# A change to a kernel

A Trainium2 kernel in raw Bass. Each change is traced through the code before it is run; then its result is given, and at the end why.

## The inputs

From the reference program:

~~~python
D_MODEL = 2048
BATCH = 1
SEQ = 256
DEPTH = 1
EPS = 1e-6
BLOCK = 128
NEG_INF = -1e30
MLA_HEADS = 8
MLA_NOPE = 128
MLA_ROPE = 64
MLA_V = 128
MLA_Q_RANK = 512
MLA_KV_RANK = 256
MLA_QK = MLA_NOPE + MLA_ROPE
ROPE_THETA = 10000.0
SWA_HEADS = 16
SWA_KV_HEADS = 2
SWA_HD = 64
SWA_GROUP = SWA_HEADS // SWA_KV_HEADS
WINDOW = 128
N_BUCKETS = 32
MAX_DISTANCE = 128
PEER_HEADS = 8
PEER_NKEYS = 128
PEER_N = PEER_NKEYS * PEER_NKEYS
PEER_DQ = 256
PEER_TOPK = 16
PEER_CHUNK = 64
MLA_OUT = MLA_HEADS * MLA_V
SWA_OUT = SWA_HEADS * SWA_HD
MIX_WIDTH = MLA_OUT + SWA_OUT
IN_SPLITS = (MLA_Q_RANK, MLA_KV_RANK, MLA_ROPE, SWA_HEADS * SWA_HD, SWA_KV_HEADS * SWA_HD, SWA_KV_HEADS * SWA_HD)
IN_COLS = sum(IN_SPLITS)
GRID_W = 64
DA_HEADS = 4
DA_HEAD_DIM = 128
DA_WIDTH = DA_HEADS * 2 * DA_HEAD_DIM
Q_BLOCK = 128
NA_HEADS = 8
NA_HEAD_DIM = 128
NA_WIDTH = NA_HEADS * NA_HEAD_DIM
NA_KH_MAX = 8
NA_KW = 16
D_FF = 4 * D_MODEL
N_BRANCHES = 2
IN_COLS_2 = sum(IN_SPLITS_2)
def setup_inputs(seed=0):
    out = dict(first_inputs(seed))
    for name, value in second_inputs(seed + 1).items():
        if name != "x":
            out[name + "_2"] = value
    return out
def setup_inputs(seed=0):
    import zlib
    import numpy as np
    out = dict(_drawn_inputs(seed))
    spreads = {}
    factors = {'swa_sinks': 2.759, 'lam_k1_2': 64.0, 'na_rpb_2': 4.796, 'lam_k2_2': 3.724}
    for name, (base, spread) in spreads.items():
        noise = np.random.default_rng([zlib.crc32(name.encode()), seed]).standard_normal(out[name].shape)
        drawn = base * np.exp(spread * noise) if base else spread * noise
        out[name] = __import__('jax').numpy.asarray(drawn.astype(out[name].dtype))
    for name, factor in factors.items():
        out[name] = (out[name] * factor).astype(out[name].dtype)
    return out
~~~

## The kernel

This version passes the check below. Parts that the changes do not touch are left out, as marked.

~~~python
import numpy as np
NPIECE = 1024
def threshold_rows():
    import math
    thr = [float(b) for b in range(17)]
    for j in range(1, 16):
        thr.append(float(math.ceil(16.0 * 8.0 ** (j / 16.0) - 1e-9)))
    thr[0] = -3.0e38
    return np.array(thr, np.float32)
def constants():
    p = np.arange(128)
    c = np.zeros((128, 882), np.float32)
# ... lines 13 to 30 left out
def build(nc, D, out):
# ... lines 32 to 39 left out
    NR, NH, NST = 5, 3, 1080
    with ExitStack() as ctx:
# ... lines 42 to 44 left out
        def sem(name):
            if name not in sems:
                sems[name] = ctx.enter_context(nc.semaphore(name))
            return sems[name]
        raw = sb("raw", [128, NR, NPIECE])
        whi = sb("whi", [128, NH, NPIECE], f32r)
        wlo = sb("wlo", [128, NH, NPIECE], f32r)
        AA = sb("AA", [128, 16, 2, 256], f32r)
        AH, AL = AA[:, :, 0, :], AA[:, :, 1, :]
# ... lines 54 to 66 left out
        PS = ctx.enter_context(nc.psum_tensor("PS", [128, 8, 512], f32))
        banks = [PS[:, i, :] for i in range(8)]
# ... lines 69 to 79 left out
        def hl(buf, k0=0):
            return lambda kt, n: buf[:, k0 + kt:k0 + kt + n, :]
        def odd(buf):
            return lambda kt, n: buf[:, (4, 14)[kt // 2]:(4, 14)[kt // 2] + n, :]
# ... lines 84 to 160 left out
        for s in range(9):
            if s == 0:
                for c in range(4):
                    plan("w_up", c, 1)
                    plan("w_up", 4 + c, 1)
                plan("w_up", 8, 8)
            elif s < 8:
                plan("w_up", 16 * s, 16)
# ... lines 169 to 175 stand in the diff
            def go(step, *a):
                if step in steps:
                    steps[step](*a)
            def up(engine, name):
                count[name] = count.get(name, 0) + 1
                latest[engine] = (sem(name), count[name])
                return latest[engine]
# ... lines 183 to 193 left out
            def fresh(engine, *toks):
                need = {}
                for s, v in flat(toks):
                    if v > max(passed.get((engine, s.name), 0), need.get(s.name, (s, 0))[1]):
                        need[s.name] = (s, v)
                for name, (s, v) in need.items():
                    passed[engine, name] = v
                return list(need.values())
# ... lines 202 to 215 left out
            def step(n_idle=1):
                for g in list(tasks):
                    if next(g, 1) == 1:
                        tasks.remove(g)
                for _ in range(n_idle):
                    if idle and next(idle[0], 1) == 1:
                        idle.pop(0)
            def take(slots):
                while not slots.free:
                    step()
                return slots.free.pop(0)
            def wait_for(slots):
                while not slots.free:
                    yield
                return slots.free.pop(0)
            def finish_tasks():
                while tasks:
                    step(0)
            def finish_idle():
                while idle:
                    step()
                finish_tasks()
            def pipelined(units, depth, at_once=1, every=1):
                active, n = [], 0
                units = list(units)
                while units or active:
                    n += 1
                    for _ in range(min(at_once, len(units), depth - len(active)) if n % every == 0 else 0):
                        active.append(units.pop(0))
# ... lines 245 to 252 left out
            def lend_banks():
                for _ in range(2):
# ... lines 255 to 264 left out
            def ensure_split(i):
                while n_split[0] <= min(i, len(order) - 1):
                    n = n_split[0]
                    while n_load[0] <= min(n + NR - 1, len(order) - 1):
# ... lines 269 to 271 left out
                    up("ACT", "hi_split")
                    up("DVE", "lo_split")
                    n_split[0] += 1
            def piece(name, k, ahead=NH - 1):
                n = at[0]
                assert order[n] == (name, k), (order[n], name, k)
                ensure_split(n + ahead)
                at[0] += 1
                return n, fresh("PE", (s_lo, n + 1))
            def used_up():
                last = up("PE", "piece_used")
                if at[0] < len(order):
                    ensure_split(at[0] + NH - 2)
                return last
            def gemm(name, first, kts, lh, ll, ltok, step_idle=1, hold=0, mid=False, lead=LEAD):
                pair, free = take(accs)
                b = [banks[2 * pair], banks[2 * pair + 1]]
                n = kts // 2
                for c in range(n):
                    while len(ltok) < (min(c + lead, n) if c >= hold else c + 1):
                        step(0)
                    i, low = piece(name, first + c)
                    high = fresh("PE", (s_hi, i + 1))
                    if mid:
                        go("mm", i, b, c, n, lh, ll, high, low, fresh("PE", ltok[c], free), (0,))
                        step(step_idle)
                        go("mm", i, b, c, n, lh, ll, [], [], [], (1,))
                    else:
                        go("mm", i, b, c, n, lh, ll, high, low, fresh("PE", ltok[c], free))
                    last = used_up()
                    if c < n - 1:
                        step(step_idle)
                return pair, b, last
            def gemm_rows(name, first, kts, lh, ll, ltok, after):
                pair, free = take(accs)
                b = [banks[2 * pair], banks[2 * pair + 1]]
                n = kts // 2
                for c in range(n - 3):
                    while len(ltok) < min(c + LEAD, n):
                        step(0)
                    i, low = piece(name, first + c)
                    go("mm", i, b, c, n, lh, ll, fresh("PE", (s_hi, i + 1)), low, fresh("PE", ltok[c], free))
                    used_up()
                    step()
                while len(ltok) < n:
                    step(0)
                held = [(piece(name, first + c, n - 1 - c), c) for c in range(n - 3, n)]
                for t in range(2):
                    go("mm_rows", [(i, c, split if t == 0 else []) for (i, split), c in held], t, b, n, lh, ll,
# ... lines 321 to 323 left out
                    else:
                        for _ in held:
                            last = up("PE", "piece_used")
                        if at[0] < len(order):
                            ensure_split(at[0])
                    after(t, b, last)
# ... lines 330 to 345 stand in the diff
            def transposed(srcs, bank, *toks):
                go("transpose", srcs, bank, fresh("PE", toks))
                return up("PE", "transposed")
            def trans_split(src, kts, hi, lo, gcol, toks, free, done, pause=True):
                for k0 in range(0, kts, 2):
                    bank, bfree = yield from wait_for(misc)
# ... lines 352 to 359 left out
                    low = up("DVE", "x_lo")
                    misc.give(bank, low)
                    done.append(low)
# ... lines 363 to 374 left out
            def late_stat(ssp, F, toks, delay):
                ss, r, box = stat(2), stat(2), []
                def later():
                    for _ in range(delay):
# ... lines 379 to 383 left out
            def late_squares(src, junk, F, toks, delay):
                ss, r, box = stat(2), stat(2), []
                def later():
                    for _ in range(delay):
# ... lines 388 to 393 left out
            def turned_rows(ready, hi, lo, g0, free, done):
                for j in range(4):
                    while len(ready) <= j:
                        yield
                    yield from trans_split(lambda kt, t: R[:, t, 512 * j + 128 * kt:512 * j + 128 * kt + 128], 4,
                                           lambda kt, m: hi(4 * j + kt, m), lambda kt, m: lo(4 * j + kt, m),
                                           lambda kt: GC[:, g0 + 4 * j + kt:g0 + 4 * j + kt + 1], ready[j], free, done)
            def head_norm(x, U, L, mul, toks, box):
                while len(halves.free) < 2:
                    yield
                t1 = [f for _, f in halves.free]
# ... lines 405 to 430 left out
            def attend(scores, U, nk, scale, sink, pslots, blocks, pv, finish, combine=None, per_head=None, added=None):
# ... lines 432 to 435 left out
                if added is None:
# ... lines 437 to 439 left out
                    go("row_exp", banks[bank], U, nk, ps, nm, sm, scale, per_head, fresh("ACT", t1, pfree))
# ... lines 441 to 487 left out
            BD = stat(128)
# ... lines 489 to 499 left out
            go("consts", fresh("PE", t_id), fresh("ACT", t_gc), fresh("DVE", t_gc))
            CS = stat(128).rearrange("p (c t j) -> p c t j", c=2, t=2)
            t_rope, t_steps = [], []
            def rope_angles():
                while len(halves.free) < 2:
                    yield
                free = [halves.free.pop(0) for _ in range(2)]
                go("angles", stat(2), fresh("DVE", t_pos, t_freq, [f for _, f in free]))
# ... lines 508 to 514 left out
                for half, _ in free:
                    halves.give(half, t_rope)
            nA = []
            tasks.append(turned_rows(t_x, hl(AH), hl(AL), 0, None, nA))
# ... lines 519 to 530 left out
            def bias_gen():
# ... lines 532 to 551 left out
                while len(rows.free) < 2 or len(halves.free) < 2 or None in pair_free:
                    yield
                load_sel(0, [f for _, f in rows.free])
                load_sel(1, [f for _, f in halves.free])
                while len(mla_scored) < 2:
# ... lines 557 to 561 left out
                for n in range(8):
                    looked[n], bfree = yield from wait_for(misc)
                    go("bias_mm", looked[n], n % 2, BD[:, 0:64], fresh("PE", t2[n], t_steps, bfree))
# ... lines 565 to 573 left out
            while not nA:
                step(0)
            ensure_split(0)
            pair, b, last = gemm("w_in_a", 0, 16, AH, AL, nA, lead=2)
            go("consts", fresh("PE", t_c), fresh("ACT", t_c), fresh("DVE", t_c))
# ... lines 579 to 582 left out
            tasks.append(trans_split(lambda kt, t: qlat[:, t, 128 * kt:128 * kt + 128], 4, hl(BH), hl(BL),
                                     lambda kt: GC[:, 16 + kt:17 + kt], te, None, nQ))
# ... lines 585 to 590 left out
            pair, b, last = gemm("w_in_a", 8, 16, AH, AL, nA, 2)
            te = evac2(pair, b, last, lambda t: swa_k[:, t, :], x_read, r=rx)
            nKV = []
            tasks.append(trans_split(lambda kt, t: swa_k[:, t, 128 * kt:128 * kt + 128], 2, hl(BH, 4), hl(BL, 4),
                                     lambda kt: GC[:, 20 + kt:21 + kt], te, None, nKV))
# ... lines 596 to 617 left out
            i, split = piece("w_in_b", 0)
# ... lines 619 to 637 left out
            step()
# ... lines 639 to 653 left out
            def swa_queries(j):
                pair, b, last = gemm("w_in_a", 16 + 8 * j, 16, AH, AL, nA)
# ... lines 656 to 690 left out
            def rope_alone(*args):
                while len(halves.free) < 2:
                    yield
                f = [f for _, f in halves.free]
                a = rope(*args[:-1], [args[-1], f])
                halves.free[:] = [(h, [a]) for h, _ in halves.free]
                return a
            def q_nope(ts, te, j):
# ... lines 699 to 701 left out
                while not a_free:
                    yield
                yield from trans_split(lambda kt, t: ts[:, t, 128 * kt:128 * kt + 128], 4, hl(AH, 4 * j), hl(AL, 4 * j),
                                       lambda kt: GC[:, 88:89], te, a_free, qt_done)
                qrows.give(ts, t_ssq, latest["PE"])
            def q_rope(ts, te, j):
# ... lines 708 to 718 left out
                while not a_free:
                    yield
                yield from trans_split(lambda kt, t: ts[:, t, 128 * kt:128 * kt + 128], 4, hl(AH, 8), hl(AL, 8),
                                       None, tr, a_free, qt_done)
                qrows.give(ts, latest["PE"])
            def q_scale():
                while len(t_ssq) < 6:
# ... lines 726 to 729 left out
            def k_nope(ts, te, j):
                h = slice(4 * j, 4 * j + 4)
# ... lines 732 to 736 left out
                while len(t_ssk) < 6:
# ... lines 738 to 748 left out
                yield from trans_split(lambda kt, t: ts[:, t, 128 * kt:128 * kt + 128], 4, hl(BH, 6 + 4 * j),
                                       hl(BL, 6 + 4 * j), lambda kt: GC[:, 89:90], tn, None, kt_done)
                krows.give(ts, latest["PE"])
            def k_rope():
                while not t_rk:
# ... lines 754 to 761 left out
                for d, hi, lo, free_d in ((1, odd(BH), odd(BL), kv_free), (0, hl(AH, 12), hl(AL, 12), a_free)):
# ... lines 763 to 768 left out
                    while not free_d:
                        yield
                    yield from trans_split(lambda kt, t: ts[:, t, 128 * kt:128 * kt + 128], 4, hi, lo, None, tr, free_d,
# ... lines 772 to 774 left out
            def keys(j):
# ... lines 776 to 779 left out
                step()
            def values(j):
                pair, b, last = gemm("w_kv_b", 2 + j, 2, BH[:, 4:6, :], BL[:, 4:6, :], nKV)
                t_v.extend(evac2(pair, b, last, lambda t: VM[:, t, 512 * j:512 * j + 512], x_read, t_kv, r=r_kv))
                step()
                return last
            def queries(j):
# ... lines 787 to 790 left out
                step()
# ... lines 792 to 800 left out
            def pairs_freed():
                for pair, slots, n in ((0, krows, 2), (1, qrows, 3), (2, prows, 1)):
                    while len(slots.free) < n or (pair == 2 and len(kt_done) < 8):
                        yield
                    pair_free[pair] = [[f for _, f in slots.free], pair_free[0]]
# ... lines 806 to 814 left out
            while len(qt_done) < 6 or len(kt_done) < 8 or not t_rq:
# ... lines 816 to 918 left out
            def sub_scores(c):
                i, split = piece("sub_keys", c)
                for q4 in range(2):
                    for t in range(2):
                        bank, bfree = take(misc)
                        end = q4 == 1 and t == 1
# ... lines 925 to 1083 left out
            while len(wB.get(0, ())) < 4:
                step()
# ... lines 1086 to 1088 left out
            for sc in range(16):
# ... lines 1090 to 1094 left out
                for j in range(4):
                    pair, b, last = gemm("peer_v", 16 * sc + 4 * j, 8, AH[:, o:o + 8, :], AL[:, o:o + 8, :], wB[sc])
# ... lines 1097 to 1114 left out
            def lam_sum(start=everything):
                for _ in range(3):
# ... lines 1117 to 1127 left out
            def qk_post(pair, b, last, name, dst, j, turn, mul):
                ts, free = take(rows)
                te = evac2(pair, b, last, lambda t: ts[:, t, :], free, t_r3, r=r3)
                def later():
                    yield
                    tt = te
                    while not t_lam:
# ... lines 1135 to 1199 left out
            def heads_normed():
# ... lines 1201 to 1215 left out
                yield from trans_split(lambda kt, t: QA[:, kt, 128 * t:128 * t + 128], 8, hl(AH, 0), hl(AL, 0),
                                       lambda kt: GC[:, 86 + kt % 2:87 + kt % 2], tt, everything, nBa)
            def branch_b():
                yield from pipelined([na_unit(h) for h in range(8)], 2)
                yield from trans_split(lambda kt, t: QN[:, kt, 128 * t:128 * t + 128], 8, hl(AH, 8), hl(AL, 8),
# ... lines 1221 to 1235 left out
            while not da_over:
                step()
# ... lines 1238 to 1250 left out
            def mixed(j, tok):
                yield
                yield from trans_split(lambda kt, t: gate[j][:, t, 128 * kt:128 * kt + 128], 4, hl(BH, 4 * j), hl(BL, 4 * j),
                                       None, tok, gates_read, nC)
            for j in range(4):
                pair, b, last = gemm("w_branch_a", 4 * j, 8, AH[:, 0:8, :], AL[:, 0:8, :], nBa)
# ... lines 1257 to 1259 left out
                pair, b, last = gemm("w_branch_b", 4 * j, 8, AH[:, 8:16, :], AL[:, 8:16, :], nBb)
# ... lines 1261 to 1276 left out
            def weigh(j, ty, t_gw, ssy):
                c = slice(512 * j, 512 * j + 512)
# ... lines 1279 to 1284 left out
            def mix_residual(r, tr, toks, lastR, ready, done):
                turned = []
                def split(j):
                    for k0, bank, tk in turned[j]:
# ... lines 1289 to 1292 left out
                        go("x_split", bank, AH[:, k0:k0 + 2, :], AL[:, k0:k0 + 2, :], g, wa, wv)
                        done.append(up("DVE", "x_lo"))
                        misc.give(bank, done[-1])
                for j in range(4):
                    a = []
                    for t in range(2):
                        go("post_add", t, slice(512 * j, 512 * j + 512), r, Y, fresh("DVE", tr, toks, lastR))
# ... lines 1300 to 1313 left out
            def mlp_squares(ready, turned):
                while len(turned) < 8:
# ... lines 1316 to 1327 left out
            def weighed_rows(j):
                c = slice(512 * j, 512 * j + 512)
# ... lines 1330 to 1337 left out
            for j in range(4):
# ... lines 1339 to 1342 left out
                else:
                    part, t_part = norm_part(ssy[:, :, 0:3], 2048, t_sq)
                    pair, b, last = gemm_rows("w_out_2", 8 * j, 16, BH, BL, nC, weighed_rows(j))
# ... lines 1346 to 1378 left out
            def up_proj(s):
                groups = [[0, 1], [2], [3]] if s == 0 else [[4 * s + q] for q in range(4)]
                for units in groups:
                    gemm_wide("w_up", units, AA, nA, up_post)
# ... lines 1383 to 1386 left out
            def end_rows(t, b, last):
                c = slice(1536, 2048)
# ... lines 1389 to 1401 left out
            def add_rows(t, chunks, toks):
                for j in chunks:
                    go("post_add", t, slice(512 * j, 512 * j + 512), r_end, ends if j == 3 else Y,
# ... lines 1405 to 1408 left out
            for s in range(9):
# ... lines 1410 to 1416 left out
                for j in range(4):
                    if d == 7 and j == 3:
                        part, t_part = norm_part(ssy[:, :, 0:3], 2048, t_sq[-6:])
                        gemm_rows("w_down", 16 * d + 4 * j, 8, BH[:, o:o + 8, :], BL[:, o:o + 8, :], wB[d], end_rows)
                        continue
                    pair, b, last = gemm("w_down", 16 * d + 4 * j, 8, BH[:, o:o + 8, :], BL[:, o:o + 8, :], wB[d])
                    c = slice(512 * j, 512 * j + 512)
# ... lines 1424 to 1434 left out
            go("end", fresh("SP", stored, g_written, list(a_written.values())))
        def tensor_program(e):
            def mm(outp, l, r, start, stop):
                return e.matmul(outp, l, r, start=start, stop=stop)
            def consts(wpe, wact=(), wdve=()):
                for mark in wpe:
                    e.wait_ge(*mark)
            def gemm_piece(i, b, c, n, lh, ll, high, low, free, kks=(0, 1)):
                s = i % NH
                for mark in free:
                    e.wait_ge(*mark)
                for mark in high:
                    e.wait_ge(*mark)
                for kk in kks:
                    kt = 2 * c + kk
                    w = slice(512 * kk, 512 * kk + 512)
# ... lines 1451 to 1457 stand in the diff
                    kt = 2 * c + kk
                    w = slice(512 * kk, 512 * kk + 512)
                    for t in range(2):
                        a = slice(128 * t, 128 * t + 128)
                        last = mm(b[t][:, :], lh[:, kt, a], wlo[:, s, w], False, kt == 2 * n - 1)
                if kks[-1] == 1:
                    last.then_inc(s_used, 1)
            def gemm_rows(held, t, b, n, lh, ll, free):
                for mark in free:
                    e.wait_ge(*mark)
                a = slice(128 * t, 128 * t + 128)
                for i, c, split in held:
                    s = i % NH
                    for mark in split:
                        e.wait_ge(*mark)
                    for kk in range(2):
# ... lines 1474 to 1505 stand in the diff
                for n, s in enumerate(srcs):
                    last = e.transpose(banks[bank][:, 128 * n:128 * n + 128], s, ident)
                last.then_inc(sem("transposed"), 1)
            def bias_mm(bank, slot, BD, ready):
                for mark in ready:
                    e.wait_ge(*mark)
                for k in range(8):
                    last = mm(banks[bank][:, 64 * k:64 * k + 64], OH[slot][:, k, :], BD, True, True)
                last.then_inc(sem("bias_looked_up"), 1)
            def kpe_mm(i, bank, split, free):
                s = i % NH
                for mark in free:
                    e.wait_ge(*mark)
                for mark in split:
                    e.wait_ge(*mark)
                o = banks[bank][0:64, 0:256]
# ... lines 1522 to 1529 stand in the diff
                    e.wait_ge(*mark)
                for t in range(2):
                    last = e.transpose(banks[bank][:, 64 * t:64 * t + 64], half[0:64, 128 * t:128 * t + 128],
                                       ident[0:64, 0:64])
                last.then_inc(sem("kpe_turned"), 1)
            def swa_scores(bank, t, h0, U, nk, ready):
                for mark in ready:
                    e.wait_ge(*mark)
                for u in range(U):
                    h = h0 + u
                    last = mm(banks[bank][:, u * nk:(u + 1) * nk], qswT[:, h // 2, 128 * t:128 * t + 128],
                              kswT[:, 2 * (h // 8) + h % 2, 0:nk], True, True)
                last.then_inc(sem("scores"), 1)
            def swa_pv(bank, pt, h0, U, nk, ready):
                for mark in ready:
                    e.wait_ge(*mark)
                for u in range(U):
                    kvh = h0 // 8
                    for kb in range(nk // 128):
                        last = mm(banks[bank][:, 64 * u:64 * u + 64], pt[:, u * nk + 128 * kb:u * nk + 128 * kb + 128],
                                  swa_k[:, kb, 384 + 64 * kvh:448 + 64 * kvh], kb == 0, kb == nk // 128 - 1)
                last.then_inc(sem("weighed"), 1)
            def mla_scores(bank, t, h0, U, nk, ready):
                for mark in ready:
                    e.wait_ge(*mark)
                a = slice(128 * t, 128 * t + 128)
                for u in range(U):
                    h = h0 + u
                    n = min(256, 512 - u * nk)
                    o = banks[bank][:, u * nk:u * nk + n]
                    for i, (ql, kl) in enumerate(((AH, BH), (AH, BL), (AL, BH))):
                        mm(o, ql[:, h, a], kl[:, 6 + h, 0:n], i == 0, False)
                    kh, kl, q = (BH, BL, (4, 5, 14, 15)[h // 2]) if h % 2 else (AH, AL, 12 + h // 2)
                    for ql, kk in ((AH, kh), (AH, kl), (AL, kh)):
                        mm(o, ql[:, 8 + h // 2, a], kk[:, q, 0:n], False, False)
                    last = mm(banks[bank][:, u * nk + 128 * t:u * nk + 128 * t + 128], ident, causal, False, True)
                last.then_inc(sem("scores"), 1)
            def mla_pv(bank, pt, h0, U, nk, ready):
                for mark in ready:
                    e.wait_ge(*mark)
                for u in range(U):
                    v0 = 128 * (h0 + u)
                    for kb in range(nk // 128):
                        last = mm(banks[bank][:, 128 * u:128 * u + 128],
# ... lines 1574 to 1576 left out
            def sub_scores(i, c, q4, t, bank, end, split, ready):
                s = i % NH
                for mark in ready:
                    e.wait_ge(*mark)
                for mark in split:
                    e.wait_ge(*mark)
                for m in range(4):
                    hp = 8 * c + 4 * q4 + m
                    w = slice(128 * (4 * q4 + m), 128 * (4 * q4 + m) + 128)
# ... lines 1586 to 1593 stand in the diff
                    e.wait_ge(*mark)
                for c in range(2):
                    last = mm(banks[bank][:, 256 * c:256 * c + 256], QA[:, 2 * h + c, 128 * t:128 * t + 128],
                              KA[:, 2 * h + c, :], True, True)
                last.then_inc(sem("scores"), 1)
            def da_pv(bank, pt, h, ready):
                for mark in ready:
                    e.wait_ge(*mark)
                for kb in range(2):
                    last = mm(banks[bank][:, 0:256], pt[:, 128 * kb:128 * kb + 128],
                              VA[:, kb, 256 * h:256 * h + 256], kb == 0, kb == 1)
                last.then_inc(sem("weighed"), 1)
            def na_scores(bank, h, ready):
                for mark in ready:
                    e.wait_ge(*mark)
                for t in range(2):
                    last = mm(banks[bank][:, 256 * t:256 * t + 256], QN[:, h, 128 * t:128 * t + 128], KN[:, h, :], True, True)
                last.then_inc(sem("scores"), 1)
            def na_pv(bank, pt, h, ready):
                for mark in ready:
                    e.wait_ge(*mark)
                for t in range(2):
                    for kb in range(2):
                        last = mm(banks[bank][:, 128 * t:128 * t + 128],
# ... lines 1618 to 1624 stand in the diff
        def scalar_program(e):
            def act(o, x, func, name, **kw):
                e.activation(o, x, func, **kw).then_inc(sem(name), 1)
            def consts(wpe, wact, wdve):
                for mark in wact:
                    e.wait_ge(*mark)
            def prime(s):
                e.wait_ge(sem("prime"), 1)
                e.activation(s[:, 1:2], s[:, 0:1], ACT.Copy)
# ... lines 1634 to 1640 stand in the diff
                for mark in landed:
                    e.wait_ge(*mark)
                act(Y[:, 0, c], R[:, 0, c], ACT.Square, "x_square_a", accum_out=ssx[:, 0, j:j + 1])
            def x_split(bank, hi, lo, g, ready, _):
                for mark in ready:
                    e.wait_ge(*mark)
                b = banks[bank][:, :].rearrange("p (k n) -> p k n", k=2)
# ... lines 1648 to 1652 left out
            def row_squares(s0, s1, j0, j1, ss, F, r, ready, _, __):
# ... lines 1654 to 1664 left out
            def evac2(b, d0, d1, r, ready, _):
# ... lines 1666 to 1680 left out
            def copy_pt(pt, bank, blocks, ready):
                for mark in ready:
                    e.wait_ge(*mark)
                act(PTb[:, pt, 0:128 * blocks], banks[bank][:, 0:128 * blocks], ACT.Copy, "pt_a")
# ... lines 1685 to 1690 left out
            def scaled_cols(dst, bank, g, ready):
                for mark in ready:
                    e.wait_ge(*mark)
                act(dst, banks[bank][:, :].rearrange("p (k n) -> p k n", k=2), ACT.Copy,
                    "k_cols" if g == 91 else "q_cols", scale=GC[:, g:g + 1])
            def kpe_out(half, bank, ready):
                for mark in ready:
                    e.wait_ge(*mark)
                act(half[0:64, 0:256], banks[bank][0:64, 0:256], ACT.Copy, "kpe_out")
            def kpe_in(bank, r, ready):
                for mark in ready:
                    e.wait_ge(*mark)
                e.activation(kpe[:, 0, :], banks[bank][:, 0:64], ACT.Copy, scale=r[:, 0:1])
                act(kpe[:, 1, :], banks[bank][:, 64:128], ACT.Copy, "kpe_in", scale=r[:, 1:2])
# ... lines 1705 to 1712 left out
            def residual_square(j, ssr, ready):
                c = slice(512 * j, 512 * j + 512)
# ... lines 1715 to 1722 left out
            def q_hi(u, qi, ready):
                for mark in ready:
                    e.wait_ge(*mark)
                act(AH[:, 2 * u:2 * u + 2, :], qsum[qi].rearrange("p (m n) -> p m n", m=2), ACT.Copy, "q_hi")
            def sub_out(c, q4, t, bank, r, ready):
# ... lines 1728 to 1730 left out
                act(SC[:, t, h0:h0 + 4, :], banks[bank][:, :].rearrange("p (h n) -> p h n", h=4), ACT.Copy, "sub_out",
# ... lines 1732 to 1737 left out
            def r2_row(bank, ready):
                for mark in ready:
                    e.wait_ge(*mark)
                act(r2row, banks[bank][:, 0:256], ACT.Copy, "r2_row")
# ... lines 1742 to 1749 left out
            def expert_split(sc, k0, ready, _):
# ... lines 1751 to 1753 left out
                act(AH[:, o:o + 2, :], glt[sc % 2][:, 256 * k0:256 * k0 + 512].rearrange("p (k n) -> p k n", k=2),
# ... lines 1755 to 1759 left out
            def cols(dst, bank, mul, ready):
                for mark in ready:
                    e.wait_ge(*mark)
                act(dst, banks[bank][:, :].rearrange("p (k n) -> p k n", k=2), ACT.Copy, "cols", scale=mul)
            def da_out(bank, h, t, ready):
                for mark in ready:
                    e.wait_ge(*mark)
                act(QA[:, 2 * h:2 * h + 2, 128 * t:128 * t + 128],
                    banks[bank][:, 0:256].rearrange("p (c n) -> p c n", c=2), ACT.Copy, "da_out")
# ... lines 1769 to 1785 left out
            walk({"prime": prime, "consts": consts, "split": split, "x_square": x_square, "x_split": x_split, "row_squares": row_squares,
# ... lines 1787 to 1794 left out
        def vector_program(e):
# ... lines 1796 to 1818 left out
                    e.wait_ge(s_vec, at[0])
                    last = e.scalar_tensor_tensor(out=y, in0=a, scalar=5.0, in1=y, op0=ALU.add, op1=ALU.mult)
                    if scale == first:
                        then(last)
                return last
            def consts(wpe, wact, wdve):
                for mark in wdve:
# ... lines 1826 to 1831 stand in the diff
                for mark in landed:
                    e.wait_ge(*mark)
                e.tensor_tensor_reduce(out=Y[:, 1, c], in0=R[:, 1, c], in1=R[:, 1, c], scale=1.0, scalar=0.0, op0=ALU.mult,
                                       op1=ALU.add, accum_out=ssx[:, 1, j:j + 1]).then_inc(sem("x_square_v"), 1)
            def norm_stat(ssp, ss, F, r, ready):
                for mark in ready:
# ... lines 1838 to 1851 left out
            def row_squares(s0, s1, j0, j1, ss, F, r, _, ready, other):
# ... lines 1853 to 1860 left out
            def x_split(bank, hi, lo, g, _, ready):
                for mark in ready:
                    e.wait_ge(*mark)
                b = banks[bank][:, :].rearrange("p (k n) -> p k n", k=2)
# ... lines 1865 to 1899 left out
            def evac2(b, d0, d1, r, _, ready):
# ... lines 1901 to 1906 left out
            def row_max(bank, U, nk, m, nm, sink, scale, per_head, ready):
                for mark in ready:
                    e.wait_ge(*mark)
                then(e.tensor_reduce(m, banks[bank][:, 0:U * nk].rearrange("p (u k) -> p u k", u=U), AX.X, ALU.max))
# ... lines 1911 to 1919 left out
            def biased_max(bank, U, nk, added, ps, m, nm, sink, ready):
                for mark in ready:
                    e.wait_ge(*mark)
                for u in range(U):
                    o, x = [v[:, u * nk:(u + 1) * nk].rearrange("p (s k) -> p s k", s=nk // 128) for v in (ps, banks[bank])]
# ... lines 1925 to 1943 left out
            def copy_pt(pt, bank, blocks, ready):
                for mark in ready:
                    e.wait_ge(*mark)
                e.tensor_copy(PTb[:, pt, 0:128 * blocks], banks[bank][:, 0:128 * blocks]).then_inc(sem("pt_v"), 1)
# ... lines 1948 to 1964 left out
            def bias_mask(bank, pair, c, ready):
# ... lines 1966 to 1968 left out
                bv = banks[bank][:, :].rearrange("p (k g h) -> p h g k", k=8, g=4)
# ... lines 1970 to 2010 left out
            def swa_out(bank, t, h0, U, ri, ready):
                for mark in ready:
                    e.wait_ge(*mark)
                e.tensor_tensor(heads(OS[:, t, :], 16)[:, h0:h0 + U, :], heads(banks[bank][:, 0:64 * U], U),
                                ri.unsqueeze(2).to_broadcast([128, U, 64]), ALU.mult).then_inc(sem("swa_out"), 1)
            def mla_out(bank, t, h0, U, ri, ready):
                for mark in ready:
                    e.wait_ge(*mark)
                e.tensor_tensor(heads(OM[:, t, :], 8)[:, h0:h0 + U, :], heads(banks[bank][:, 0:128 * U], U),
# ... lines 2020 to 2054 left out
            def residual(b, j, ready):
                c = slice(512 * j, 512 * j + 512)
# ... lines 2057 to 2061 left out
            def scaled_residual(b, j, r, ready):
                c = slice(512 * j, 512 * j + 512)
# ... lines 2064 to 2078 left out
            def q_lo(u, qi, ready):
                for mark in ready:
                    e.wait_ge(*mark)
                k = slice(2 * u, 2 * u + 2)
                e.tensor_tensor(AL[:, k, :], qsum[qi].rearrange("p (m n) -> p m n", m=2), bf(AH[:, k, :]),
# ... lines 2084 to 2122 left out
            def rank_halves(hs, ready):
                for mark in ready:
                    e.wait_ge(*mark)
                s = slice(16 * hs.start, 16 * hs.stop)
# ... lines 2127 to 2150 left out
            def expert_ids(t, hs, ready):
                for mark in ready:
                    e.wait_ge(*mark)
                s = slice(16 * hs.start, 16 * hs.stop)
# ... lines 2155 to 2185 left out
            def expert_split(sc, k0, _, ready):
# ... lines 2187 to 2189 left out
                e.tensor_tensor(AL[:, o:o + 2, :], glt[sc % 2][:, 256 * k0:256 * k0 + 512].rearrange("p (k n) -> p k n", k=2),
                                bf(AH[:, o:o + 2, :]), ALU.subtract).then_inc(sem("expert_lo"), 1)
# ... lines 2192 to 2220 left out
            def na_out(bank, h, ri, ready):
                for mark in ready:
                    e.wait_ge(*mark)
                e.tensor_tensor(QN[:, h, :].rearrange("p (t n) -> p t n", t=2),
                                banks[bank][:, 0:256].rearrange("p (t n) -> p t n", t=2),
# ... lines 2226 to 2319 left out
        def gpsimd_program(e):
            def prime(s):
                e.memset(s, 1.0).then_inc(sem("prime"), 1)
            def load_inputs(BD):
                e.dma_start(GC[:, :], D["gain_cols"]).then_inc(sem("gain_cols_landed"), 16)
                e.dma_start(POS[:, :], D["pos"]).then_inc(sem("pos_landed"), 16)
                e.dma_start(C[:, 834:882], D["consts"][:, 834:882]).then_inc(sem("freq_landed"), 16)
# ... lines 2327 to 2374 left out
        def sync_program(e):
            def load_inputs(_):
                e.dma_start(ident, D["consts"][:, 0:128]).then_inc(sem("ident_landed"), 16)
# ... lines 2378 to 2380 left out
            def load_consts():
                e.dma_start(C[:, 128:834], D["consts"][:, 128:834]).then_inc(sem("consts_landed"), 16)
            def load_piece(m):
                name, k = order[m]
                if m >= NR:
                    e.wait_ge(s_lo, m - NR + 1)
# ... lines 2387 to 2402 left out
            def end(landed):
# ... lines 2404 to 2410 left out
        def _(e):
            sync_program(nc.sync)
        @block.gpsimd
        def _(e):
            gpsimd_program(nc.gpsimd)
        @block.scalar
        def _(e):
            scalar_program(nc.scalar)
        @block.vector
        def _(e):
            vector_program(nc.vector)
        @block.tensor
        def _(e):
# ... lines 2424 to 2443 left out
    I = {k: np.asarray(v) for k, v in inputs.items()}
# ... lines 2445 to 2505 left out
~~~

## The check

Each version is built for the chip and then run in the instruction-level simulator with its race detector on. The run must end, and the outputs must be finite and agree with the reference within bounds. A version can fail by a data race, a semaphore race, a deadlock, NaN or inf, wrong values, a read of memory that it has not written, or a refusal by the build. The simulator fills memory that was never written with NaN and refuses most reads of bytes that still belong to an earlier tile.

## Change 1, to the kernel above

~~~diff
--- before.py
+++ after.py
@@ -169,7 +169,8 @@
             if s >= 1:
                 plan("w_down", 16 * (s - 1), 16)
         s_raw = [sem(f"raw_landed{i}") for i in range(NR)]
-        s_hi, s_lo, s_used = sem("hi_split"), sem("lo_split"), sem("piece_used")
+        s_hi, s_lo = sem("hi_split"), sem("lo_split")
+        s_hi_used, s_used = sem("piece_hi_used"), sem("piece_used")
         s_vec = sem("vector_step")
         def walk(steps):
             count, latest, passed = {}, {}, {}
@@ -330,16 +331,21 @@
                 return pair, b, last
             def gemm_wide(name, units, both, toks, post, lead=2):
                 taken = [take(accs) for _ in units]
-                for c in range(4):
-                    while len(toks) < min(2 * c + lead, 8):
+                at_once = 2 if len(units) == 1 else 1
+                for c0 in range(0, 4, at_once):
+                    while len(toks) < min(2 * (c0 + at_once - 1) + lead, 8):
                         step(0)
                     for n, (u, (pair, free)) in enumerate(zip(units, taken)):
-                        i, low = piece(name, 4 * u + c)
-                        high = fresh("PE", (s_hi, i + 1))
-                        b = [banks[2 * pair], banks[2 * pair + 1]]
-                        go("mm_wide", i, b, c, both, high, low, fresh("PE", toks[2 * c:2 * c + 2], free))
+                        held = []
+                        for c in range(c0, c0 + at_once):
+                            i, low = piece(name, 4 * u + c, NH - 1 - (c - c0))
+                            held.append((i, c, fresh("PE", (s_hi, i + 1)), low, fresh("PE", toks[2 * c:2 * c + 2], free)))
+                        go("mm_wide", held, [banks[2 * pair], banks[2 * pair + 1]], both)
+                        for _ in held[1:]:
+                            last = up("PE", "piece_used")
+                            step()
                         last = used_up()
-                        if c == 3:
+                        if held[-1][1] == 3:
                             post(u, pair, last)
                         elif n < len(units):
                             step()
@@ -1451,7 +1457,9 @@
                     for t in range(2):
                         a = slice(128 * t, 128 * t + 128)
                         mm(b[t][:, :], lh[:, kt, a], whi[:, s, w], kt == 0, False)
-                        mm(b[t][:, :], ll[:, kt, a], whi[:, s, w], False, False)
+                        last = mm(b[t][:, :], ll[:, kt, a], whi[:, s, w], False, False)
+                if kks[-1] == 1:
+                    last.then_inc(s_hi_used, 1)
                 for mark in low:
                     e.wait_ge(*mark)
                 for kk in kks:
@@ -1474,32 +1482,35 @@
                         kt = 2 * c + kk
                         w = slice(512 * kk, 512 * kk + 512)
                         mm(b[t][:, :], lh[:, kt, a], whi[:, s, w], False, False)
-                        mm(b[t][:, :], lh[:, kt, a], wlo[:, s, w], False, False)
-                        last = mm(b[t][:, :], ll[:, kt, a], whi[:, s, w], False, kt == 2 * n - 1)
+                        high = mm(b[t][:, :], ll[:, kt, a], whi[:, s, w], False, False)
+                        last = mm(b[t][:, :], lh[:, kt, a], wlo[:, s, w], False, kt == 2 * n - 1)
                     if t == 1:
+                        high.then_inc(s_hi_used, 1)
                         last.then_inc(s_used, 1)
                 if t == 0:
                     last.then_inc(sem("rows_done"), 1)
-            def wide_piece(i, b, c, both, high, low, free):
-                s = i % NH
-                for mark in free:
-                    e.wait_ge(*mark)
-                for mark in high:
-                    e.wait_ge(*mark)
-                for kk in range(4):
-                    kt = 4 * c + kk
-                    x = both[:, kt, :, :].rearrange("p a n -> p (a n)")
-                    for m in range(2):
-                        w = slice(256 * kk + 128 * m, 256 * kk + 128 * m + 128)
-                        mm(b[m][:, :], whi[:, s, w], x, kt == 0, False)
-                for mark in low:
-                    e.wait_ge(*mark)
-                for kk in range(4):
-                    kt = 4 * c + kk
-                    for m in range(2):
-                        w = slice(256 * kk + 128 * m, 256 * kk + 128 * m + 128)
-                        last = mm(b[m][:, 0:256], wlo[:, s, w], both[:, kt, 0, :], False, kt == 15)
-                last.then_inc(s_used, 1)
+            def wide_pieces(held, b, both):
+                for i, c, high, low, free in held:
+                    for mark in free:
+                        e.wait_ge(*mark)
+                    for mark in high:
+                        e.wait_ge(*mark)
+                    for kk in range(4):
+                        kt = 4 * c + kk
+                        x = both[:, kt, :, :].rearrange("p a n -> p (a n)")
+                        for m in range(2):
+                            w = slice(256 * kk + 128 * m, 256 * kk + 128 * m + 128)
+                            last = mm(b[m][:, :], whi[:, i % NH, w], x, kt == 0, False)
+                    last.then_inc(s_hi_used, 1)
+                for i, c, high, low, free in held:
+                    for mark in low:
+                        e.wait_ge(*mark)
+                    for kk in range(4):
+                        kt = 4 * c + kk
+                        for m in range(2):
+                            w = slice(256 * kk + 128 * m, 256 * kk + 128 * m + 128)
+                            last = mm(b[m][:, 0:256], wlo[:, i % NH, w], both[:, kt, 0, :], False, kt == 15)
+                    last.then_inc(s_used, 1)
             def transpose(srcs, bank, ready):
                 for mark in ready:
                     e.wait_ge(*mark)
@@ -1522,8 +1533,9 @@
                 for kt in range(16):
                     w = slice(64 * kt, 64 * kt + 64)
                     mm(o, whi[:, s, w], AH[:, kt, :], kt == 0, False)
-                    mm(o, wlo[:, s, w], AH[:, kt, :], False, False)
-                    last = mm(o, whi[:, s, w], AL[:, kt, :], False, kt == 15)
+                    high = mm(o, whi[:, s, w], AL[:, kt, :], False, False)
+                    last = mm(o, wlo[:, s, w], AH[:, kt, :], False, kt == 15)
+                high.then_inc(s_hi_used, 1)
                 last.then_inc(s_used, 1)
             def kpe_turn(half, bank, ready):
                 for mark in ready:
@@ -1586,8 +1598,10 @@
                     a = slice(128 * t, 128 * t + 128)
                     o = banks[bank][:, 128 * m:128 * m + 128]
                     mm(o, AH[:, hp, a], whi[:, s, w], True, False)
-                    mm(o, AH[:, hp, a], wlo[:, s, w], False, False)
-                    last = mm(o, AL[:, hp, a], whi[:, s, w], False, True)
+                    high = mm(o, AL[:, hp, a], whi[:, s, w], False, False)
+                    last = mm(o, AH[:, hp, a], wlo[:, s, w], False, True)
+                if end:
+                    high.then_inc(s_hi_used, 1)
                 last.then_inc(s_used if end else sem("sub_scores"), 1)
             def da_scores(bank, h, t, ready):
                 for mark in ready:
@@ -1618,7 +1632,7 @@
                                   pt[:, 256 * t + 128 * kb:256 * t + 128 * kb + 128],
                                   VN[:, kb, 128 * h:128 * h + 128], kb == 0, kb == 1)
                 last.then_inc(sem("weighed"), 1)
-            walk({"consts": consts, "mm": gemm_piece, "mm_rows": gemm_rows, "mm_wide": wide_piece, "transpose": transpose, "bias_mm": bias_mm,
+            walk({"consts": consts, "mm": gemm_piece, "mm_rows": gemm_rows, "mm_wide": wide_pieces, "transpose": transpose, "bias_mm": bias_mm,
                   "kpe_mm": kpe_mm, "kpe_turn": kpe_turn, "swa_scores": swa_scores, "swa_pv": swa_pv,
                   "mla_scores": mla_scores, "mla_pv": mla_pv, "sub_scores": sub_scores,
                   "da_scores": da_scores, "da_pv": da_pv, "na_scores": na_scores, "na_pv": na_pv})
@@ -1634,7 +1648,7 @@
             def split(n):
                 e.wait_ge(s_raw[n % NR], 16 * (n // NR + 1))
                 if n >= NH:
-                    e.wait_ge(s_used, n - NH + 1)
+                    e.wait_ge(s_hi_used, n - NH + 1)
                 e.activation(whi[:, n % NH, :], raw[:, n % NR, :], ACT.Copy).then_inc(s_hi, 1)
             def x_square(j, ssx, landed, _):
                 c = slice(512 * j, 512 * j + 512)
@@ -1826,6 +1840,8 @@
                     e.wait_ge(*mark)
             def split(n):
                 e.wait_ge(s_hi, n + 1)
+                if n >= NH:
+                    e.wait_ge(s_used, n - NH + 1)
                 e.tensor_tensor(wlo[:, n % NH, :], raw[:, n % NR, :], bf(whi[:, n % NH, :]), ALU.subtract).then_inc(s_lo, 1)
             def x_square(j, ssx, _, landed):
                 c = slice(512 * j, 512 * j + 512)
~~~

### Trace

1. The hunks in order.
 - Semaphores: `s_hi_used` ("piece_hi_used") joins `s_used`.
 - `gemm_wide`: single units take two pieces per `mm_wide` call, with `NH - 1 - (c - c0)` as split lead and an extra `up("PE", "piece_used")`.
 - `gemm_piece`: the last high matmul increments `s_hi_used`.
 - `gemm_rows`, `kpe_mm`, `sub_scores`: the `wlo` matmul moves last, and the last `whi` matmul increments `s_hi_used`.
 - `wide_pieces`: all held high parts run, then all held low parts.
 - ACT `split`: the slot wait for `whi[:, n % 3]` moves from `s_used` to `s_hi_used`.
 - DVE `split`: gains a wait on `s_used` for `wlo[:, n % 3]`.

2. Does every piece increment `s_hi_used` exactly once? The PE step table lists `mm`, `mm_rows`, `mm_wide`, `kpe_mm` and `sub_scores` as the steps that read `whi`. `gemm_piece` increments under `kks[-1] == 1`, so the split call `(0,)` then `(1,)` gives one. `gemm_rows` increments only at t == 1, once per held piece. `sub_scores` increments only under `if end`, the fourth of its four calls. `kpe_mm` and each entry of `held` give one. Pieces are consumed in order, so value v means that the high reads of pieces 0..v-1 are done.

3. Does `piece_used` stay in step with the planner's `count`? For a pair, `held[1:]` has one entry, so one `up` plus one `used_up` make two, matching two `last.then_inc(s_used, 1)`. For `[0, 1]`, `at_once` is 1 and `held[1:]` is empty. The order there is c, 4 + c, as `plan` has it.

4. Are the token bounds right? With one unit and the default `lead` of 2, c0 = 0 requires min(2·1+2, 8) = 4 tokens, and slices 0:2 and 2:4 are read. With c0 = 2 it requires 8, and 4:6 and 6:8 are read. The closing test `held[-1][1] == 3` fires on the second pair. Both index sets are covered.

5. Can the pair deadlock? Take pieces n and n+1. The first `piece` calls `ensure_split(n + 2)`, the second `ensure_split(n + 1 + 1)`, the same limit. ACT split n+2 waits `s_hi_used >= n`, and DVE split n+2 waits `s_used >= n`, both met by pieces up to n-1, already on the PE queue. Split n+3 comes only with `used_up`, after `mm_wide` is emitted; it waits for n+1, which that call supplies. In `gemm_rows` the leads 2, 1, 0 reach the same last piece. No cycle appears in the printed lines.

6. Is `fresh` misused by the reordering? `low` of the first piece is computed before `high` of the second but waited later. The marks are on different semaphores, `s_lo` and `s_hi`, and the second `low` is waited after the first. No wait is dropped that an earlier instruction needed.

7. Is the accumulation intact? In `gemm_rows`, `kpe_mm` and `sub_scores` the start stays on the same first matmul, and the stop goes to the new last one. In `wide_pieces`, `kt == 0` starts each bank only at c = 0, kk = 0; the low parts of pieces 0 and 1 come later without start. The TensorE page of the Trainium skill says that matmuls start and complete in program order, so the increments on `high` cover all earlier `whi` reads.

8. The remaining slot question: who reads `whi[:, s, :]`? PE does, and so does DVE: `e.tensor_tensor(wlo[:, n % NH, :], raw[:, n % NR, :], bf(whi[:, n % NH, :]), ALU.subtract)`. ACT split n overwrites slot n % 3, which held piece n-3. So ACT must follow both the PE high reads and DVE's `lo` read of piece n-3.

9. Before the change ACT waited `s_used >= n - 2`. That increment sat on the low matmul of piece n-3, behind PE's wait `s_lo >= n - 2`, so DVE's read was covered by PE's wait. Now ACT waits `s_hi_used >= n - 2`. In `gemm_piece` that increment comes before `for mark in low`. The high part waits only for `free`, `s_hi` and tokens.

10. Concrete trip: split n = 10, slot 1, replacing piece 7. ACT waits `s_raw[0]` at 16·3 = 48 and `s_hi_used >= 8`. The latter means that PE did piece 7's high matmuls, after piece 6's low part in a plain gemm, so `s_lo >= 7`: DVE finished split 6. Split 7 on DVE needs `s_lo` to become 8, which neither of these two waits shows.

11. Does the load close it? `load_piece(10)` waits `s_lo >= 10 - 5 + 1 = 6`, meaning DVE splits 0..5 are done. Split 7 is not included. So the landed raw piece does not order the DVE read.

12. Does DVE's own order close it? DVE split 7 runs after `s_hi >= 8`, which only orders it after ACT's write of piece 7. DVE's new wait on `s_used` delays the writer of `wlo`, and if anything makes split 7 later. It adds nothing to ACT.

13. The pair makes the gap wider. For pieces n and n+1 in `wide_pieces`, both high parts and both `s_hi_used` increments precede every `low` wait of the pair. ACT split n+4 needs `s_hi_used >= n + 2`; at that point PE has only passed `s_lo` for piece n-1. DVE splits n and n+1 are both unordered by the piece semaphores; slot (n+4) % 3 is the one DVE split n+1 reads.

14. Could other traffic order it by accident? Tokens such as `x_lo` can carry DVE order through PE to ACT when they are emitted after the split. In a gemm whose tokens have all been passed, such as `gemm("w_in_a", 16 + 8 * j, 16, AH, AL, nA)` in its later pieces, or the last units of `w_up`, `fresh` returns nothing for `ltok[c]`, and `free` matters only for the first piece. What background tasks make ACT wait on DVE there lies partly in left-out lines, but it would have to happen between every consecutive pair of pieces.

15. `gemm_rows`, `kpe_mm` and `sub_scores` are not exposed: they wait `split`, an `s_lo` mark, before any `whi` matmul, so there the high increment still implies DVE's read. The exposure is in `mm` and `mm_wide`, most of the pieces.

16. Weighing: counts, bounds, accumulation and liveness hold. ACT's write of `whi` against DVE's read of the same slot three pieces earlier has lost the edge that ran through `low`. On time alone DVE is probably done first, so values could be right, but the race detector looks for an order, and the printed waits give none. The forecast is a data race on `whi` between ACT `split(n)` and DVE `split(n - 3)`; the remaining doubt is incidental ordering in unseen tasks.

Verdict before the run: it fails with a data race (chance of passing: 13 in 100).

### Result

The version failed with a data race.

~~~text
RaceCondition: Single-core race (core 0)
WRITE(whi) without proper synchronization with prior op READ(whi) which is DVE instruction #61, but this WRITE is only synchronized with DVE instructions through #59.
Prior Instruction I-8310 : DVE TensorTensor wait:S[piece_used]>=9 out=[dt.float32r@wlo_set+2048:[[3072, 128], [1, 1024]]] in=[dt.float32@raw_set+1024:[[5120, 128], [1, 1024]], dt.float32@whi_set+2048:[[3072, 128], [1, 1024]]] op=AluOpType.subtract  update:S[lo_split]++1
Current Instruction I-3476 : ACT Activation wait:S[piece_hi_used]>=12 out=[dt.float32r@whi_set+2048:[[3072, 128], [1, 1024]]] in=[dt.float32@raw_set+4096:[[5120, 128], [1, 1024]], 0, 1, 0] func=ActivationFunctionType.Copy  update:S[hi_split]++1
~~~

## Trying a fix

Steps 8 and 9 found it. `piece_used>=9` marks DVE split 11 and `piece_hi_used>=12` marks ACT split 14, both on `whi` slot 2 (offset 2048). The repair must give ACT `split(n)` a wait for `s_lo` of piece n-3, the slot's DVE reader.

~~~diff
--- before.py
+++ after.py
@@ -1650,4 +1650,5 @@
                 if n >= NH:
                     e.wait_ge(s_hi_used, n - NH + 1)
+                    e.wait_ge(s_lo, n - NH + 1)
                 e.activation(whi[:, n % NH, :], raw[:, n % NR, :], ACT.Copy).then_inc(s_hi, 1)
             def x_square(j, ssx, landed, _):
~~~

With `s_lo >= n - 2`, ACT overwrites a `whi` slot only after DVE has read it; `s_hi_used` still covers PE, and `wlo` stays free of ACT's wait. DVE split n-3 is emitted earlier and needs only earlier ACT splits and PE pieces up to n-6, so no cycle follows. The remaining risk is an order in left-out lines that once ran through ACT's `s_used` wait; this seems small. Chance of passing: 89 in 100.

The patched version passed the check.

The pass confirms that ordering ACT's overwrite of `whi` after DVE's subtraction removes the reported race; the patched version was not run on a chip. The patch cures the fault and keeps the early release by PE's high matmuls. It gives up only ACT running ahead of DVE's read of the slot, which was the fault. The "must" before the run was too strong: PE could also restore the edge by waiting for `low` before the matmul that increments `s_hi_used`, which would hold that matmul back; this was not tried. The moved matmuls and the paired pieces were not tested alone.

## Why change 1 failed

The deciding rule, from the Trainium skill's architecture page, is that engines run in parallel and synchronize only through semaphores. Before the change, ACT's wait on `s_used` protected DVE's read by transitivity: each piece's last matmul stood behind PE's wait on `s_lo`. On a chip without the restored wait, ACT may overwrite `whi` before the subtraction reads it and corrupt `wlo`; that was not run.

The trace in hindsight. The forecast was right, by the right cause. Steps 8 to 12 decided it, though their example n = 10 comes four pieces before the reported split.

Step 7 is false in "the start stays on the same first matmul" for `gemm_rows`: every matmul printed there has start False, the start being in `gemm_piece`.

Step 9's "sat on the low matmul" holds only for `gemm_piece` and `wide_piece`: before the change, the last matmul in `gemm_rows`, `kpe_mm` and `sub_scores` read `whi`, though it too stood behind the `s_lo` wait.

Step 15 is too wide in naming all of `mm`: with `mid` set, the call for `(0,)` waits for `low` before the call for `(1,)` increments `s_hi_used`, so such a piece is not exposed.

Step 14 is false in "between every consecutive pair of pieces": one DVE-to-ACT edge placed after split n-1 covers splits n-3 to n-1, hence three later ACT splits. That step also leaned on left-out lines; the failing run settles its doubt, since no such edge covered the reported read. The pair of step 13 was likely not what was reported: the piece concerned probably belongs to the second `w_in_a` gemm. The patched version's pass agrees with steps 3 to 5 on counts and liveness.

To carry over. When a buffer's release is moved to an earlier semaphore, list every engine that reads or writes the buffer, and check whether the old increment covered one of them only through another wait standing before it.
